# A change to a kernel

A Trainium2 kernel in raw Bass. Each change is traced through the code before it is run; then its result is given, and at the end why.

## The inputs

From the reference program:

~~~python
D_MODEL = 1024
BATCH = 1
SEQ = 512
DEPTH = 2
CHUNK = 64
N_MIXERS = 2
N_MLSTM = (DEPTH + 1) // 2
N_DIFF = DEPTH // 2
M_HEADS = 4
M_DK = D_MODEL // M_HEADS
M_DV = D_MODEL // M_HEADS
M_CONV = 4
M_IN_COLS = 2 * M_HEADS * M_DK + 2 * M_HEADS * M_DV + 2 * M_HEADS
D_HEADS = 8
D_HD = D_MODEL // (2 * D_HEADS)
D_VD = 2 * D_HD
D_IN_COLS = 3 * D_HEADS * D_VD
Q_BLOCK = 128
REL_BUCKETS = 32
REL_MAX_DIST = 128
D_FF = 2816
FFN_CONV = 3
LN_EPS = 1e-5
DEEPNORM_ALPHA = (2.0 * DEPTH) ** 0.25
DEEPNORM_BETA = (8.0 * DEPTH) ** -0.25
N_A = DEPTH // 2
N_B = DEPTH - N_A
N_VRES = max(N_A - 1, 0)
HEAD_DIM = 64
N_HEADS = D_MODEL // HEAD_DIM
D_FF_2 = 4 * D_MODEL
DECAY_LORA = 64
AAA_LORA = 64
MV_LORA = 32
GATE_LORA = 160
N_MOD = 6
NORM_EPS = 1e-6
GN_EPS = 64e-5
L2_EPS = 1e-12
_drawn_inputs = setup_inputs
def setup_inputs(seed=0):
    out = dict(first_inputs(seed))
    for name, value in second_inputs(seed + 1).items():
        if name != "x":
            out[name + "_2"] = value
    return out
def setup_inputs(seed=0):
    import zlib
    import numpy as np
    out = dict(_drawn_inputs(seed))
    spreads = {}
    factors = {'m_conv_b': 5.471,
     'm_norm_g': 8.0,
     'd_norm_g': 8.0,
     'f_conv_b': 4.06,
     'rw_w1_2': 8.0,
     'rw_w2_2': 8.0,
     'rw_kk_2': 4.665,
     'rw_ka_2': 4.245,
     'rw_lnw_2': 5.213,
     'rw_lnb_2': 8.0,
     'kv_norm_g_2': 8.0,
     'kv_mod_b_2': 8.0,
     'kv_kg_2': 8.0,
     'fx_qg_2': 8.0,
     'final_g_2': 2.73}
    for name, (base, spread) in spreads.items():
        noise = np.random.default_rng([zlib.crc32(name.encode()), seed]).standard_normal(out[name].shape)
        drawn = base * np.exp(spread * noise) if base else spread * noise
        out[name] = __import__('jax').numpy.asarray(drawn.astype(out[name].dtype))
    for name, factor in factors.items():
        out[name] = (out[name] * factor).astype(out[name].dtype)
    return out
~~~

## The kernel

This version passes the check below. Parts that the changes do not touch are left out, as marked.

~~~python
import math
from contextlib import ExitStack
import numpy as np
import concourse.bass as bass
from concourse import mybir
from concourse.alu_op_type import AluOpType as ALU
F32 = mybir.dt.float32
F32R = mybir.dt.float32r
ACT = mybir.ActivationFunctionType
AX = mybir.AxisListType.X
P = 128
D = 1024
S = 512
KT = D // P
# ... lines 15 to 17 left out
GN_EPS = 64e-5
# ... lines 19 to 27 left out
HD = 64
# ... lines 29 to 44 left out
    before = (row < col) & same
    core = [ident, flip, causal_q, causal_k]
    up = []
# ... lines 48 to 79 left out
class Signal:
    def __init__(self, nc, name):
        self.sem, self.name, self.n, self.named = nc.alloc_semaphore(name), name, 0, {}
    def up(self, *key):
        self.n += 1
        if key:
            self.mark(*key)
        return self.sem, 1
    def landed(self, *key):
        self.n += 16
        if key:
            self.mark(*key)
        return self.sem, 16
    def mark(self, *key):
        assert self.named.get(key, self.n) == self.n, key
        self.named[key] = self.n
class Quiet:
    def then_inc(self, sem, by):
        return self
QUIET = Quiet()
class Queue:
    def __init__(self, e, live):
        self.e, self.live, self.level = e, live, {}
    def wait_ge(self, signal, *key):
        if not self.live:
            return
        value = signal.named[key] if key else signal.n
        if value > self.level.get(signal.name, 0):
            self.level[signal.name] = value
            self.e.wait_ge(signal.sem, value)
# ... lines 110 to 115 left out
    def activation(self, out, in_, f, **kw):
        return self.e.activation(out, in_, f, **kw) if self.live else QUIET
    def tensor_tensor(self, out, a, b, op):
        return self.e.tensor_tensor(out, a, b, op) if self.live else QUIET
    def tensor_scalar(self, out, a, s1, s2, op0, op1=None):
        if not self.live:
            return QUIET
        if op1 is None:
            return self.e.tensor_scalar(out, a, s1, None, op0)
        return self.e.tensor_scalar(out, a, s1, s2, op0, op1)
# ... lines 126 to 131 left out
    def tensor_reduce(self, out, a, op, **kw):
        return self.e.tensor_reduce(out, a, AX, op, **kw) if self.live else QUIET
# ... lines 134 to 137 left out
    def reciprocal(self, out, a):
        return self.e.reciprocal(out, a) if self.live else QUIET
# ... lines 140 to 143 left out
    def dma_start(self, out, in_, scattered=False):
        return self.e.dma_start(out, in_, allow_slow_non_contiguous=scattered) if self.live else QUIET
class Arena:
    def __init__(self, nc, base, end):
        self.nc, self.top, self.end = nc, base, end
    def take(self, name, shape, dtype=F32):
        at = -(-self.top // 64) * 64
        size = 4
        for n in shape[1:]:
            size *= n
        self.top = at + size
        assert self.top <= self.end, (name, self.top - self.end)
        return self.nc.alloc_sbuf_tensor_at(name, shape, dtype, offset=at)
# ... lines 157 to 174 left out
class Net:
    def __init__(self, nc, ctx, args, out, scratch, gate_rows):
        self.nc, self.a, self.out, self.scratch, self.gate_rows = nc, args, out, scratch, gate_rows
        self.T, self.V = Signal(nc, "tensor_done"), Signal(nc, "vector_done")
        self.A, self.G = Signal(nc, "scalar_done"), Signal(nc, "pool_done")
        self.weights_in = [Signal(nc, f"weights_in{i}") for i in range(SLOTS)]
        self.ada_in = [Signal(nc, f"ada_in{i}") for i in range(2)]
        self.first_in = [[Signal(nc, f"first_in{b}{s}") for s in range(2)] for b in range(4)]
        self.ln_in = [Signal(nc, f"ln_in{n}") for n in range(4)]
        self.gates_out = Signal(nc, "gates_out")
        self.gates_in = Signal(nc, "gates_in")
        self.early_in = Signal(nc, "early_in")
        self.params_in = Signal(nc, "params_in")
# ... lines 188 to 193 stand in the diff
        self.bias_out = Signal(nc, "bias_out")
        self.bias_in = Signal(nc, "bias_in")
        self.buckets_in = Signal(nc, "buckets_in")
# ... lines 197 to 203 stand in the diff
        self.layout()
        self.linears()
    def layout(self):
        ar = self.ar = Arena(self.nc, -(-self.nc.sbuf_base // 64) * 64, self.nc.sbuf_usable_end)
        take = ar.take
# ... lines 209 to 214 left out
        self.ncols = sum(n for _, n in COLUMN_PARAMS)
# ... lines 216 to 222 left out
        self.small = take("small", [P, 96])
        self.fold, self.eps = self.small[:, 64:80], self.small[:, 80:82]
        self.X = take("x_natural", [P, TT, D])
        self.aring = take("ada_ring", [P, 2, 2048])
        self.aacc = take("ada_acc", [P, 512])
        weights = -(-ar.top // 64) * 64
        self.ring = take("weight_ring", [P, SLOTS, 2048])
        ar.top = weights
# ... lines 231 to 235 left out
        lin = ar.top
        self.first_w = take("first_ada", [P, 4, KT, 512])
        self.first_acc, self.rows = take("first_acc", [P, 3, 512]), take("param_rows", [P, 7, P])
        ar.top = lin
        self.d_hot, self.d_tab = take("d_hot", [32, ROWS]), take("d_tab", [32, A_HEADS])
        self.d_vals = take("d_vals", [A_HEADS, ROWS])
        ar.top = lin
        self.m_o = take("m_o", [P, TT, D])
        mix = ar.top
# ... lines 245 to 248 left out
        ar.top = base
# ... lines 250 to 254 left out
        ar.top = mix
# ... lines 256 to 263 left out
        ar.top = lin + 12 * 4096
        self.r_xn = [take(f"r_xn{t}", [P, D]) for t in range(2)]
        ar.top = lin + 18 * 4096
        ar.top = lin + 20 * 4096
        self.junk = take("squares_junk", [P, S])
        ar.top = lin + 18 * 4096
        self.r_wide = self.aring[:, 0, 0:D]
        self.r_xn += [take(f"r_xn{t}", [P, D]) for t in range(2, TT)]
        ar.top = lin
        self.d_lam = take("d_lam", [P, 4 * HD])
        ar.top = lin
        self.d_o = take("d_o", [P, TT, D])
        mix = ar.top
        self.d_qk, self.d_v = take("d_qk", [P, 16, S]), take("d_v", [P, TT, D])
        self.d_bias = take("d_bias", [P, A_HEADS * S])
        ar.top = base
# ... lines 280 to 283 left out
        ar.top = mix
        self.d_gain = take("d_gain", [P, KT])
        self.d_gb, self.d_ln, self.d_lnst = self.norm_tiles("d", lin + 17 * 4096 + 2048)
        ar.top = lin
        self.r_r, self.r_k, self.r_v = [take(n, [P, TT, D]) for n in ("r_r", "r_k", "r_v")]
        self.r_tw, self.r_ta, self.r_sg = take("r_tw", [65, S]), take("r_ta", [65, S]), take("r_sg", [P, 2, S])
        mix = ar.top
        self.r_u = take("r_u", [P, KT, S])
        ar.top = base
# ... lines 293 to 313 stand in the diff
            gb = take(f"g{layer}_gate_rows", [P, D])
            early = ar.top
            xn = take(f"g{layer}_xn", [P, TT, D])
            ar.top = early
            hid = [take(f"g{layer}_hidden_{x}", [P, 16, S], F32R) for x in ("high", "low")]
            self.g.append({"gb": gb, "xn": xn, "hid": hid, "relu": take(f"g{layer}_relu", [P, 4, S])})
        ar.top = lin
        self.x_k, self.x_v, self.x_q, self.x_gate = [take(n, [P, TT, D]) for n in ("x_k", "x_v", "x_q", "x_gate")]
        self.x_xn = [self.x_gate[:, t, :] for t in range(3)] + [self.x_q[:, 1, :]]
        self.x_f, self.x_fb, self.x_sm = take("x_f", [16, 2, S]), take("x_fb", [16, 1]), take("x_sm", [P, 192])
        self.x_gain, self.x_f2 = take("x_gain", [P, 2, HD]), take("x_cum_parts", [P, S])
        self.x_gw = self.gate_tiles("x", 16, 16)
        self.x_cum, self.x_cum_high = take("x_cum", [16, S]), take("x_cum_high", [16, S], F32R)
        ar.top = base
# ... lines 328 to 332 left out
        ar.top = lin + 4 * 4 * 4096
        self.x_gb = self.x_k[:, 0, :]
        ar.top = lin + 19 * 4096
        self.z_g = take("z_gain", [P, D])
    def gate_tiles(self, s, n, rows):
        take = self.ar.take
# ... lines 339 to 341 left out
        take = self.ar.take
# ... lines 343 to 360 left out
        lin = []
# ... lines 362 to 370 left out
        up, down = a["f_w_up"], a["f_w_down"]
# ... lines 372 to 402 left out
        self.lin = {x.name: x for x in lin}
        self.weights = [tile for x in lin for tile in x.tiles()]
        self.break_at = self.lin["r_out"].first
        after = {"r": "r_r", "m u": "m_qk", "m o u": "m_out", "f0": "f0_up0", "d u": "d_qk", "d o u": "d_out", "f1": "f1_up0",
                 "r o u": "r_out", "g0": "g0_up0", "x kv": "x_k", "x q": "x_q", "x o u": "x_out", "g1": "g1_up0"}
# ... lines 408 to 423 left out
    def join(self, q, own, tag):
        own.mark("join", tag)
# ... lines 426 to 434 left out
    def sync_program(self, sp):
        a = self.a
        sp.dma_start(self.ident_t[:], a["core_constants"]).then_inc(*self.core_in.landed("core"))
# ... lines 438 to 443 left out
        for name, dst, src, last in self.param_parts():
            if dst[0] > 0:
                sp.dma_start(self.rows[dst[1]:dst[2], dst[0], :], src).then_inc(*self.params_in.landed(*(("rows",) if last else ())))
        self.sp_linear(sp, "m_qk")
        sp.wait_ge(self.V, "first summed", 3)
        sp.dma_start(self.d_hot[:], a["bucket_onehot"]).then_inc(*self.buckets_in.landed())
        sp.dma_start(self.d_tab[:], a["rel_bias"]).then_inc(*self.buckets_in.landed("table"))
        for name in ("m_v", "m_o", "m_out", "f0_up0", "f0_dn0", "f0_up1", "f0_dn1", "d_qk", "d_v"):
            self.sp_linear(sp, name)
# ... lines 453 to 460 stand in the diff
        for name in ("g0_up0", "g0_dn0", "g0_up1", "g0_dn1", "x_k", "x_v", "x_q", "x_gate"):
            self.sp_linear(sp, name)
        self.sp_linear(sp, "x_out")
        for name in ("g1_up0", "g1_dn0", "g1_up1", "g1_dn1"):
            self.sp_linear(sp, name)
        out = self.out.rearrange("b (t p) d -> p (b t) d", p=P)
        for t in range(TT):
            sp.wait_ge(self.V, "z", t)
            sp.dma_start(out[:, t, :], self.X[:, t, :]).then_inc(*self.stored.landed())
# ... lines 470 to 483 left out
    def sp_first(self, sp, b):
        w = self.ada_blocks[b][0]
        for s in range(2):
            src = w[s * 512:(s + 1) * 512, :].rearrange("(k p) n -> p k n", p=P)
            sp.dma_start(self.first_w[:, b, 4 * s:4 * s + 4, :], src).then_inc(*self.first_in[b][s].landed("first"))
    def sp_weight(self, sp, w):
        _, src, nk, width = self.weights[w]
# ... lines 491 to 493 left out
        sp.dma_start(dst, src).then_inc(*self.weights_in[w % SLOTS].landed(w))
    def sp_linear(self, sp, name):
        L = self.lin[name]
        per = len(L.pieces)
        for i in range(L.turns):
            for w in range(L.first + i * per, L.first + (i + 1) * per):
                if w >= AHEAD:
                    self.sp_weight(sp, w)
            if i < len(L.ada):
                self.sp_ada(sp, L.ada[i])
    def sp_ada(self, sp, b):
        w = self.ada_blocks[b][0]
        for s in range(2):
# ... lines 507 to 510 left out
            sp.dma_start(dst, src).then_inc(*self.ada_in[s].landed(b))
    def act_split(self, a, w):
        _, _, nk, width = self.weights[w]
# ... lines 514 to 518 left out
    def dve_split(self, v, w):
        _, _, nk, width = self.weights[w]
# ... lines 521 to 611 left out
    def dve_ada_take(self, v, b):
        _, bias, at, _ = self.ada_blocks[b]
# ... lines 614 to 633 left out
    def act_gate_store(self, a, st):
# ... lines 635 to 637 left out
        a.dma_start(dst, self.mod[:, col:col + 8], True).then_inc(*self.gates_out.landed())
    def act_gate_load(self, a, st, tile):
        a.wait_ge(self.gates_out)
        src = self.gate_rows[list(GATES).index(st)].partition_broadcast(P)
        a.dma_start(tile, src).then_inc(*self.gates_in.landed(st))
# ... lines 643 to 646 left out
    def dve_modulate(self, v, st, col, g):
        self.modulated(v, col, 16)
        v.scalar_tensor_tensor(self.small[:, 0:8], self.mod[:, col + 8:col + 16], D ** 0.5, g, ALU.mult, ALU.mult).then_inc(
# ... lines 650 to 654 left out
    def pe_turn(self, pe, st, src, fs=range(KT)):
        for f in fs:
# ... lines 657 to 661 left out
            m.then_inc(*self.T.up("turned", st, f))
            self.free[b] = (self.A, "full", st, f)
    def act_turn(self, a, st, scale, bias, fs=range(KT)):
        for f in fs:
# ... lines 666 to 668 left out
            a.wait_ge(self.T, "turned", st, f)
# ... lines 670 to 685 left out
    def act_norm_rows(self, a, tiles, n):
        a.dma_start(tiles[0][:], self.row("ln_g")[n * D:(n + 1) * D].partition_broadcast(P)).then_inc(*self.ln_in[n].landed())
        a.dma_start(tiles[1][:], self.row("ln_b")[n * D:(n + 1) * D].partition_broadcast(P)).then_inc(*self.ln_in[n].landed("rows"))
    def dve_residual(self, v, name, st, gates, alpha, lnst=None, follow=None):
        L = self.lin[name]
        v.wait_ge(self.gates_in, st)
# ... lines 692 to 736 left out
    def dve_ln_var(self, v, st, lnst, t):
        v.wait_ge(self.V)
        v.bn_aggr(lnst[:, t, 12:14], lnst[:, t, 0:12]).then_inc(*self.V.up("var", st, t))
    def dve_ln_shift(self, v, st, lnst, t):
        mean, rstd, shift = [lnst[:, t, j:j + 1] for j in (12, 14, 15)]
        v.wait_ge(self.A, "dev", st, t)
        v.reciprocal(rstd, rstd).then_inc(*self.V.up())
# ... lines 744 to 749 left out
    def act_ln_dev(self, a, st, lnst, t):
        a.wait_ge(self.V, "var", st, t)
        a.activation(lnst[:, t, 14:15], lnst[:, t, 13:14], ACT.Sqrt, bias=self.eps[:, 0:1]).then_inc(*self.A.up("dev", st, t))
# ... lines 753 to 758 left out
    def dve_ln_rows(self, v, st, tiles, n, t, turned):
        x = self.X[:, t, :]
        v.wait_ge(self.T, "turned", turned, KT - 1)
# ... lines 762 to 766 left out
    def pe_turn_late(self, pe, st, src, ready):
        for ts_, fs in ((range(TT - 1), range(4)), (range(TT - 1), range(4, KT)), ((TT - 1,), range(KT))):
            for f in fs:
# ... lines 770 to 775 left out
                if t == TT - 1:
                    m.then_inc(*self.T.up("turned", st, f))
                    self.free[b] = (self.A, "full", st, f)
    def pe_gates(self, pe, s, bank, rows, tiles):
        _, high, low = tiles
# ... lines 781 to 788 left out
    def dve_gate_parts(self, v, s, parts, tiles):
# ... lines 790 to 793 left out
        v.wait_ge(self.stage_in, "gate w", s)
# ... lines 795 to 807 left out
    def dve_inv_sqrt(self, v, key, val, scale, eps):
        v.wait_ge(self.V)
        v.tensor_scalar(val, val, scale, eps, ALU.mult, ALU.add).then_inc(*self.V.up("var", key))
        v.wait_ge(self.A, "dev", key)
        v.reciprocal(val, val).then_inc(*self.V.up("rsqrt", key))
    def act_inv_sqrt(self, a, key, val):
        a.wait_ge(self.V, "var", key)
        a.activation(val, val, ACT.Sqrt).then_inc(*self.A.up("dev", key))
    def act_squares(self, a, name, i, t):
        a.wait_ge(self.V, "x", name, i, t)
        a.wait_ge(self.A)
        a.activation(self.junk[:], self.X[:, t, i * 512:(i + 1) * 512], ACT.Square,
                     accum_out=self.small[:, 24 + 4 * i + t:25 + 4 * i + t]).then_inc(*self.A.up("squares", name, i, t))
    def dve_rms_eps(self, v, name):
# ... lines 822 to 824 left out
        v.tensor_scalar(first, first, D * NORM_EPS, None, ALU.add).then_inc(*self.V.up("first half", name))
    def dve_rms(self, v, st, t):
        ss = self.small[:, 16 + t:17 + t]
        v.wait_ge(self.A, "dev", st, t)
        v.reciprocal(ss, ss).then_inc(*self.V.up("rms", st, t))
# ... lines 830 to 834 left out
    def act_rms_dev(self, a, st, name, t):
# ... lines 836 to 838 left out
        a.activation(self.small[:, 16 + t:17 + t], self.small[:, 28 + t:29 + t], ACT.Sqrt, bias=self.small[:, 24 + t:25 + t]).then_inc(
            *self.A.up("dev", st, t))
    def act_normed(self, a, st, xn, t):
        a.wait_ge(self.V, "rms", st, t)
        a.activation(xn(t), self.X[:, t, :], ACT.Copy, scale=self.small[:, 16 + t:17 + t]).then_inc(*self.A.up("normed", st, t))
# ... lines 844 to 847 left out
    def act_loads(self, a):
        for name, dst, src, last in self.param_parts():
            if dst[0] == 0:
                a.dma_start(self.rows[dst[1]:dst[2], 0, :], src).then_inc(*self.early_in.landed())
        self.early_in.mark("rows")
        a.dma_start(self.X[:], self.a["x"].rearrange("b (t p) d -> p (b t) d", p=P)).then_inc(*self.x_in.landed("x"))
# ... lines 854 to 867 left out
    def pe_first(self, pe):
        pe.wait_ge(self.core_in, "core")
        pe.wait_ge(self.early_in, "rows")
# ... lines 871 to 880 left out
        pe.wait_ge(self.x_in, "x")
# ... lines 882 to 892 left out
    def pe_params(self, pe):
        pe.wait_ge(self.params_in, "rows")
# ... lines 895 to 926 left out
    def dve_first(self, v):
        v.memset(self.ones[:], 1.0).then_inc(*self.V.up("ones"))
        v.memset(self.eps[:, 0:1], LN_EPS).then_inc(*self.V.up())
        v.memset(self.eps[:, 1:2], D * NORM_EPS).then_inc(*self.V.up())
# ... lines 931 to 958 left out
    def dve_first_take(self, v, b, bank):
        _, bias, at, _ = self.ada_blocks[b]
# ... lines 961 to 971 left out
    def act_m_loads(self, a):
        w = self.a["m_w_in"][0][:, 4 * D:4 * D + 8]
        a.dma_start(self.m_gw[0][:], w.rearrange("(k p) n -> p k n", p=P)).then_inc(*self.stage_in.landed())
# ... lines 975 to 1107 left out
    def pe_m_cell(self, pe):
        _, _, _, G, R, t0 = self.m_rows()
        width, _ = self.m_widths()
# ... lines 1111 to 1154 left out
    def act_m_cell(self, a):
# ... lines 1156 to 1160 left out
        for h in range(M_HEADS):
            if h + 1 < M_HEADS:
                self.act_m_prepare(a, h + 1)
            for t in range(TT):
                a.wait_ge(self.V, "m x", h, t)
                a.wait_ge(self.A)
                a.activation(self.m_junk[:], self.m_hn[:, t % 2, :], ACT.Square,
                             accum_out=self.m_sm[:, 16 + h + 4 * t:17 + h + 4 * t]).then_inc(*self.A.up("m sq", h, t))
# ... lines 1169 to 1186 left out
    def dve_m_cell(self, v):
# ... lines 1188 to 1193 left out
        for h in range(M_HEADS):
# ... lines 1195 to 1203 left out
            for t in range(TT):
# ... lines 1205 to 1213 left out
                v.reciprocal(den, den).then_inc(*self.V.up())
                x, o = self.m_hn[:, t % 2, :], self.m_o[:, t, h * M_D:(h + 1) * M_D]
                v.wait_ge(self.V)
                if h or t >= 2:
                    v.wait_ge(self.A, "m sq", h if t >= 2 else h - 1, (t - 2) % 4)
# ... lines 1219 to 1222 left out
        v.wait_ge(self.A, "m sq", M_HEADS - 1, TT - 1)
# ... lines 1224 to 1231 left out
        before = "d" if l else "m"
# ... lines 1233 to 1273 left out
    def dve_ffn_up(self, v, l, name, off, rows=None):
        f, L = self.f[l], self.lin[name]
        for i in range(L.turns):
# ... lines 1277 to 1280 left out
            for b in range(4):
                acc = f["g" if b >= 2 else "a"][:, b % 2, :]
                w, _ = self.f_column(l, i, off, b)
# ... lines 1284 to 1306 left out
        before, tiles = ("d", self.d_ln) if l else ("m", self.m_ln)
# ... lines 1308 to 1316 left out
    def dve_r_behind(self, v, t):
# ... lines 1318 to 1323 left out
        v.wait_ge(self.A, "dev", "f1", t)
        v.reciprocal(rstd, rstd).then_inc(*self.V.up())
# ... lines 1326 to 1329 left out
    def act_r_normed(self, a, t):
# ... lines 1331 to 1333 left out
        a.activation(self.r_wide[:], self.X[:, t, :], ACT.Square, accum_out=self.small[:, 24 + t:25 + t]).then_inc(*self.A.up())
        a.wait_ge(self.A)
        a.activation(self.small[:, 16 + t:17 + t], self.small[:, 24 + t:25 + t], ACT.Sqrt, bias=self.eps[:, 1:2]).then_inc(
# ... lines 1337 to 1348 left out
    def act_diff(self, a):
# ... lines 1350 to 1356 left out
        a.dma_start(self.d_lam[:], self.row("d_lambda").partition_broadcast(P)).then_inc(*self.lambda_in.landed("rows"))
        a.wait_ge(self.V, "rows", "f0", TT - 1)
        skew = bass.AP(tensor=self.scratch.tensor, offset=0, ap=[[1, P], [ROWS, A_HEADS], [1, S]])
        a.dma_start(self.d_bias[:].rearrange("p (h j) -> p h j", h=A_HEADS), skew).then_inc(*self.bias_in.landed("skewed"))
# ... lines 1361 to 1364 left out
        a.activation(self.small[:, 84:86], self.small[:, 84:86], ACT.Exp).then_inc(*self.A.up("d lam"))
# ... lines 1366 to 1400 left out
    def dve_d_lambda(self, v):
        lam = lambda j: self.d_lam[:, j * HD:(j + 1) * HD]
        v.wait_ge(self.lambda_in, "rows")
        for j in (0, 2):
            v.tensor_tensor(lam(j), lam(j), lam(j + 1), ALU.mult).then_inc(*self.V.up())
            v.wait_ge(self.V)
            v.tensor_reduce(self.small[:, 84 + j // 2:85 + j // 2], lam(j), ALU.add).then_inc(*self.V.up())
# ... lines 1408 to 1433 left out
    def pe_d_turned(self, pe, g):
# ... lines 1435 to 1440 left out
        m.then_inc(*self.T.up("d turned", g))
# ... lines 1442 to 1452 left out
    def act_diff_heads(self, a):
        sm = self.d_sm
        self.act_d_queries(a, 0)
        for g in range(D_UNITS + 3):
            if g < D_UNITS:
                h, i = divmod(g, TT)
                n, z = (i + 1) * P, g % 3
                for c in range(2):
# ... lines 1461 to 1463 left out
                    a.activation(self.d_p[:, z, c, 0:n], self.bank[2 * z + c][:, 0:n], ACT.Exp, bias=sm[:, 8 + 2 * z + c:9 + 2 * z + c],
                                 accum_out=sm[:, 16 + 2 * z + c:17 + 2 * z + c]).then_inc(*self.A.up("d exp", g, c))
                if i == 1 and h + 1 < A_HEADS:
                    self.act_d_queries(a, h + 1)
            if 2 <= g < D_UNITS + 2:
                u = g - 2
                n = (u % TT + 1) * P
                a.wait_ge(self.T, "d turned", u)
# ... lines 1472 to 1478 left out
    def act_d_square(self, a, g):
# ... lines 1480 to 1482 left out
        a.activation(self.d_junk[:], self.d_o[:, i, h * A_VD:(h + 1) * A_VD], ACT.Square,
                     accum_out=self.d_sm[:, 32 + h + 8 * i:33 + h + 8 * i]).then_inc(*self.A.up("d sq", g))
    def act_d_queries(self, a, h):
        if h >= 2:
            a.wait_ge(self.T, "d scores", 4 * h - 5, 1)
        a.activation(self.d_qh[:, h % 2, :], self.d_qk[:, h, :], ACT.Copy, scale=HD ** -0.5).then_inc(*self.A.up("d queries", h))
# ... lines 1489 to 1492 left out
    def dve_diff_heads(self, v):
        sm, lam = self.d_sm, self.small[:, 84:87]
        self.dve_d_keys(v, 0)
        for g in range(D_UNITS + 3):
# ... lines 1497 to 1507 left out
            if 1 <= g <= D_UNITS:
# ... lines 1509 to 1513 left out
                v.reciprocal(rc, sm[:, 16 + 2 * z:18 + 2 * z]).then_inc(*self.V.up())
                v.wait_ge(self.V)
                v.tensor_tensor(rc[:, 1:2], rc[:, 1:2], lam[:, 2:3], ALU.mult).then_inc(*self.V.up())
                if u >= 2:
                    v.wait_ge(self.T, "d turned", u - 2)
# ... lines 1519 to 1527 left out
        v.wait_ge(self.A, "d sq", D_UNITS - 1)
# ... lines 1529 to 1537 left out
    def r_linears(self):
        return (0, "r_r", self.r_r), (2, "r_k", self.r_k), (3, "r_v", self.r_v)
    def r_mix(self, v, j, f, out):
        diff = self.r_v[:].rearrange("p t (h s) -> p (t h) s", h=2)
        mu = self.cols["rw_mu_2"][:, 8 * j + f:8 * j + f + 1]
        return v.scalar_tensor_tensor(out, diff[:, f, :], mu, self.r_u[:, f, :], ALU.mult, ALU.add)
    def pe_rwkv(self, pe):
# ... lines 1545 to 1547 left out
        pe.wait_ge(self.stage_in, "r in")
        for j, parts in self.r_loras():
            for b, (w, n0, n, out, fn) in enumerate(parts):
                pe.wait_ge(*self.free[4 + b])
                for f in range(KT):
                    pe.wait_ge(self.V, "r mix", j, f)
                    m = pe.matmul(self.bank[4 + b][0:n, :], w[:, f, n0:n0 + n], self.r_xj[:, f, :], f == 0, f == KT - 1)
                m.then_inc(*self.T.up("r lora", j, b))
                self.free[4 + b] = (self.A, "r lora", j, b)
        self.join(pe, self.T, "r lin start")
        for j, name, dst in self.r_linears():
            self.pe_linear_t(pe, name, self.u, self.A, u=name)
# ... lines 1560 to 1566 stand in the diff
                pe.matmul(self.bank[b][:], self.r_sg[:, 0, t * P:(t + 1) * P], self.r_g2a[:, c], True, False)
                pe.matmul(self.bank[b][:], self.r_sg[0:32, 1, t * P:(t + 1) * P], self.r_g2b[:, c], False, True).then_inc(
                    *self.T.up("r gate", t, h))
                self.free[b] = (self.V, "r gated", t, h)
        self.join(pe, self.T, "r gated")
        self.pe_turn(pe, "r o u", lambda t: self.r_r[:, t, :])
        self.pe_linear_t(pe, "r_out", self.u, self.V, u="r o u")
    def act_rwkv(self, a):
        cut = lambda n: self.a[n][0].rearrange("(k p) n -> p k n", p=P)
        a.dma_start(self.r_w1[:], cut("rw_w1_2")).then_inc(*self.stage_in.landed())
        a.dma_start(self.r_a1[:], cut("rw_a1_2")).then_inc(*self.stage_in.landed())
        a.dma_start(self.r_g1[:], cut("rw_g1_2")).then_inc(*self.stage_in.landed("r in"))
        sc, sh = self.modulation(MOD_W["mod_w0"])
        a.wait_ge(self.V, "scales", "r u")
        for f in (0, 2, 4, 6):
            a.wait_ge(self.T, "turned", "r", f)
# ... lines 1583 to 1590 left out
        self.act_r_high(a, "r_r", None, range(KT))
        for (j, name, dst), after in zip(mixes, mixes[1:] + (None,)):
# ... lines 1593 to 1598 left out
                self.act_r_high(a, after[1], name, range(4))
            self.act_r_evict(a, name, 1, dst)
            if after:
                self.act_r_high(a, after[1], name, range(4, KT))
        self.act_gate_store(a, "g0")
# ... lines 1604 to 1611 stand in the diff
            self.act_split(a, w)
        self.act_turn(a, "r o u", None, None)
        self.act_residual(a, "r_out", lambda t: self.act_normed_behind(a, "g0", "r_out", lambda t: self.g[0]["xn"][:, t, :], t),
                          lambda t: self.act_squares(a, "r_out", 0, t))
    def dve_rwkv(self, v):
        sc, sh = self.modulation(MOD_W["mod_w0"])
        v.wait_ge(self.T, "turned", "r", KT - 1)
        v.memset(self.r_tw[64:65, :], 1.0).then_inc(*self.V.up())
        v.memset(self.r_ta[64:65, :], 1.0).then_inc(*self.V.up())
        for f in (1, 3, 5, 7):
            v.wait_ge(self.T, "turned", "r", f)
            v.tensor_scalar(self.r_u[:, f, :], self.bank[self.turn_bank("r", f)][:], sc[:, f:f + 1], sh[:, f:f + 1], ALU.mult, ALU.add).then_inc(
                *self.V.up("kept", f))
        diff = self.r_v[:].rearrange("p t (h s) -> p (t h) s", h=2)
# ... lines 1626 to 1631 left out
        before = None
        for j, parts in self.r_loras():
# ... lines 1634 to 1636 left out
            for f in range(KT):
                self.r_mix(v, j, f, self.r_xj[:, f, :]).then_inc(*self.V.up("r mix", j, f))
# ... lines 1639 to 1641 left out
        for (j, name, dst), after in zip(mixes, mixes[1:] + (None,)):
# ... lines 1643 to 1651 left out
        for t in range(TT):
            for h in range(2):
                c = slice(512 * h, 512 * h + 512)
                v.wait_ge(self.T, "r gate", t, h)
                v.tensor_tensor(self.r_r[:, t, c], self.r_r[:, t, c], self.bank[2 * t + h][:], ALU.mult).then_inc(
# ... lines 1657 to 1692 left out
    def wkv_tiles(self):
        ring = self.aring[:].rearrange("p a n -> p (a n)")
        tiles = [ring[:, j * 512:(j + 1) * 512] for j in range(8)]
        take = iter(tiles + self.w_tiles)
# ... lines 1697 to 1699 left out
        w.SGM, w.AV, w.LC, w.E1, w.E2, w.E3, w.E4, w.KKn, w.KM = [next(take) for _ in range(9)]
# ... lines 1701 to 1706 left out
        w.Y, w.QT, w.MT, w.NC, w.tmp = [next(take) for _ in range(5)]
        cst = self.w_cst
        w.upto, w.same, w.both = cst[:, 0:P], cst[:, P:2 * P], cst[:, 2 * P:3 * P]
        w.up = [cst[:, 3 * P + l * CH:3 * P + (l + 1) * CH] for l in range(6)]
        w.stack, w.chunk = cst[:, 6 * P:6 * P + HD], cst[:, 6 * P + HD:6 * P + HD + 2]
        w.n2, w.mu, w.var = sm[:, 32:40], sm[:, 40:48], sm[:, 48:56]
        return w
# ... lines 1714 to 1723 stand in the diff
        self.sp_wkv_states(sp, 7)
    def sp_wkv_vectors(self, sp, p):
        col = slice(p * P, (p + 1) * P)
        if p:
            sp.wait_ge(self.V, "w vectors", p - 1)
            sp.wait_ge(self.G, "w bonus", p - 1)
        for j, n in enumerate(("rw_kk_2", "rw_ka_2", "rw_rk_2")):
            sp.dma_start(self.w_par[:, j, :], self.row(n)[col].partition_broadcast(P)).then_inc(*self.wkv_par_in.landed())
        self.wkv_par_in.mark(p)
        if p:
            sp.wait_ge(self.T, "w lora", p - 1)
        for j, (n, n0) in enumerate((("rw_w2_2", "rw_w0_2"), ("rw_a2_2", "rw_a0_2"))):
            sp.dma_start(self.w_wa[0:64, j, :], self.a[n][0][:, col]).then_inc(*self.wkv_wa_in.landed())
            sp.dma_start(self.w_wa[64:65, j, :], self.a[n0][:, col]).then_inc(*self.wkv_wa_in.landed())
        self.wkv_wa_in.mark(p)
    def sp_wkv_states(self, sp, p):
        if p:
            sp.wait_ge(self.V, "w stored", p - 1)
        for j, n in enumerate(("rw_lnw_2", "rw_lnb_2")):
            src = self.row(n)[p * P:(p + 1) * P].partition_broadcast(P)
            sp.dma_start(self.w_lnp[:, j, :], src).then_inc(*self.wkv_ln_in.landed())
        self.wkv_ln_in.mark(p)
    def windows(self, vectors, inverse, states):
        NV, NI, NS = 16, 33, 16
        window((vectors(0), NV))
        window((vectors(1), NV), (inverse(0), NI))
        for w in range(1, 7):
            window((states(w - 1), NS), (inverse(w), NI), (vectors(w + 1), NV))
        window((states(6), NS), (inverse(7), NI))
# ... lines 1753 to 1775 stand in the diff
        o = w.sets[p % 2]
        yield
        pe.wait_ge(self.wkv_wa_in, p)
        for b in (2, 3):
            if b in self.free:
# ... lines 1781 to 1812 left out
    def act_w_vectors(self, a, w, p):
# ... lines 1814 to 1847 left out
        a.activation(quarters(o["V"]), self.r_v[:, :, p * P:(p + 1) * P], ACT.Copy).then_inc(*self.A.up())
# ... lines 1849 to 1851 left out
    def dve_w_vectors(self, v, w, p):
# ... lines 1853 to 1858 left out
        v.wait_ge(self.wkv_par_in, p)
# ... lines 1860 to 1866 left out
        v.tensor_reduce(n2, groups(KM), ALU.add).then_inc(*self.V.up("w n2", p))
# ... lines 1868 to 1877 left out
        v.reciprocal(n2, n2).then_inc(*self.V.up())
        v.wait_ge(self.V)
        v.tensor_tensor(groups(KKn), groups(KKn), each(n2), ALU.mult).then_inc(*self.V.up())
# ... lines 1881 to 1907 left out
        v.tensor_copy(o["KT"], self.bank[3][:]).then_inc(*self.V.up("w KT", p))
        v.wait_ge(self.G, "w bonus", p)
        v.tensor_reduce(o["bonus"], groups(w.E3), ALU.add).then_inc(*self.V.up("w vectors", p))
# ... lines 1911 to 1930 left out
    def pe_w_inverse(self, pe, w, p):
        o = w.sets[p % 2]
        V = quarters(o["V"])
# ... lines 1934 to 2002 left out
        for h, hd in enumerate(w.heads):
# ... lines 2004 to 2007 left out
            for t, c, at in blocks:
# ... lines 2009 to 2011 left out
                turned = self.bank[0 if c.start else 5]
# ... lines 2013 to 2028 left out
    def act_w_inverse(self, a, w, p):
# ... lines 2030 to 2056 left out
        for _ in range(4):
# ... lines 2058 to 2061 left out
        a.activation(w.Y.rearrange("p (t h d) -> p h t d", t=TT, h=2),
                     self.bank[4][:].rearrange("p (h t d) -> p h t d", h=2, t=TT), ACT.Copy).then_inc(*self.A.up("w Y", p))
        yield
    def dve_w_inverse(self, v, w, p):
# ... lines 2066 to 2088 left out
                    v.tensor_tensor(hd["T"], hd["T"], chunks(self.bank[h][:, 0:TT * CH]), ALU.add).then_inc(*self.V.up("w t", p, h, l))
# ... lines 2090 to 2093 left out
        for _ in range(4):
# ... lines 2095 to 2098 left out
        v.tensor_tensor(w.MT.rearrange("p (c d) -> p c d", c=8), w.stack.unsqueeze(1).to_broadcast([P, 8, HD]),
                        o["decay"].unsqueeze(2).to_broadcast([P, 8, HD]), ALU.mult).then_inc(*self.V.up("w dm", p))
        for _ in range(4):
# ... lines 2102 to 2132 left out
        for _ in range(9):
            yield
    def pe_w_states(self, pe, w, p):
        mt = w.MT.rearrange("p (c d) -> p c d", c=8)
        S_all = self.w_sall
        for c in range(8):
# ... lines 2139 to 2141 left out
            else:
                pe.wait_ge(self.V, "w nc", p, 1)
                pe.wait_ge(self.A, "w Y", p)
            pe.wait_ge(*self.free[b])
            for h in range(2):
                m = pe.matmul(self.bank[b][hs(h), 0:HD], mt[hs(h), c, :], S_all[hs(h), c, :], True, True)
# ... lines 2148 to 2153 left out
        for c in range(8):
            t, half = divmod(c, 2)
            for h in range(2):
                oc = t * P + HD * h
                m = pe.matmul(self.bank[4 + h][hs(half), oc:oc + HD], w.QT[hs(h), t * P + HD * half:t * P + HD * half + HD],
                              S_all[hs(h), c, :], True, True)
        m.then_inc(*self.T.up("w q", p))
        self.free[4], self.free[5] = (self.V, "w y", p, 0), (self.V, "w y", p, 1)
        for _ in range(6):
            yield
    def act_w_states(self, a, w, p):
# ... lines 2165 to 2177 stand in the diff
        o = w.sets[p % 2]
        Y, tmp, S_all = w.Y, w.tmp, self.w_sall
        nt = w.NC.rearrange("p (c d) -> p c d", c=8)
        wide = lambda j: self.w_lnp[:, j, :].unsqueeze(1).to_broadcast([P, TT, P])
        v.wait_ge(self.V)
        v.tensor_tensor(groups(tmp), groups(o["V"]), each(o["bonus"]), ALU.mult).then_inc(*self.V.up("w tmp", p))
        for c in range(8):
            v.wait_ge(self.T, "w st", p, c)
            v.tensor_tensor(S_all[:, c + 1, :], self.bank[4 + c % 2][:, 0:HD], nt[:, c, :], ALU.add).then_inc(*self.V.up("w s", p, c))
# ... lines 2187 to 2189 left out
        v.wait_ge(self.A, "w Y", p)
        for h in range(2):
            y = quarters(Y)[:, :, hs(h)]
            v.tensor_tensor(y, y, quarters(self.bank[4 + h][:])[:, :, hs(h)], ALU.add).then_inc(*self.V.up("w y", p, h))
        v.wait_ge(self.V)
        v.tensor_reduce(w.mu, groups(Y), ALU.add).then_inc(*self.V.up())
        v.wait_ge(self.V)
        v.tensor_scalar(w.mu, w.mu, -1.0 / HD, None, ALU.mult).then_inc(*self.V.up())
        yield
        v.wait_ge(self.V)
# ... lines 2200 to 2215 stand in the diff
    def pool_w_states(self, g, w, p):
        for _ in range(14):
            yield
    def pe_mlp(self, pe, l):
        st = f"g{l}"
# ... lines 2221 to 2225 left out
    def act_mlp(self, a, l):
        st, g = f"g{l}", self.g[l]
        base = MOD_W["mod_w0"] + 48 * l
        self.act_gate_load(a, st, g["gb"][:])
# ... lines 2230 to 2233 left out
        for h in range(2):
            up = f"{st}_up{h}"
            for i in range(4):
                for b in range(4):
# ... lines 2238 to 2240 left out
                    elif h:
# ... lines 2242 to 2297 left out
    def act_fox(self, a):
        a.dma_start(self.x_gw[0][:], self.a["kv_w_2"][:, 2 * D:2 * D + 16].rearrange("(k p) n -> p k n", p=P)).then_inc(
            *self.stage_in.landed())
        a.dma_start(self.x_fb[:], self.a["kv_fb_2"].rearrange("(p o) -> p o", o=1)).then_inc(*self.stage_in.landed())
        a.dma_start(self.x_gain[:, 0, :], self.row("fx_qg_2").partition_broadcast(P)).then_inc(*self.stage_in.landed())
        a.dma_start(self.x_gain[:, 1, :], self.row("kv_kg_2").partition_broadcast(P)).then_inc(*self.stage_in.landed("gate w", "x"))
# ... lines 2304 to 2316 left out
        sq = self.stage[:].rearrange("p a s -> p (a s)")
        for t in range(TT):
            if t:
                a.wait_ge(self.V, "x k sum", t - 1)
            a.activation(sq, self.x_k[:, t, :], ACT.Square).then_inc(*self.A.up("x k sq", t))
# ... lines 2322 to 2332 left out
    def dve_fox(self, v):
# ... lines 2334 to 2342 left out
        for t in range(TT):
            v.wait_ge(self.A, "x k sq", t)
            v.tensor_reduce(sm[:, 64 + 16 * t:80 + 16 * t], self.stage[:].rearrange("p a (g d) -> p (a g) d", d=HD),
                            ALU.add).then_inc(*self.V.up("x k sum", t))
        for i in range(2):
            self.dve_ahead_all(v, "x_q", i)
            self.dve_ahead(v, "x_q", i, 1)
            for t in range(TT):
                x, sq = self.x_q[:, t, i * 512:(i + 1) * 512], self.stage[:, t % 2, :]
                v.wait_ge(self.A, "got", "x_q", i, t)
                v.wait_ge(self.V)
                v.tensor_tensor(sq, x, x, ALU.mult).then_inc(*self.V.up())
                v.wait_ge(self.V)
                v.tensor_reduce(sm[:, i * 8 + 16 * t:i * 8 + 16 * t + 8], sq.rearrange("p (g d) -> p g d", d=HD), ALU.add).then_inc(
# ... lines 2357 to 2375 left out
    def dve_forget(self, v):
# ... lines 2377 to 2396 left out
        v.tensor_scalar(self.x_gain[:, 0, :], self.x_gain[:, 0, :], HD ** -0.5, None, ALU.mult).then_inc(*self.V.up())
# ... lines 2398 to 2408 left out
    def pe_x_turned(self, pe, p):
# ... lines 2410 to 2416 left out
        m.then_inc(*self.T.up("x turned", p))
# ... lines 2418 to 2449 left out
    def act_fox_heads(self, a):
        self.act_x_taken(a, 0)
        for g in range(X_UNITS + 2):
            if g < X_UNITS:
# ... lines 2454 to 2459 left out
                a.activation(self.x_p[:, g % 3, 0:n], self.bank[g % 3][:, 0:n], ACT.Exp, bias=self.x_sm[:, 128 + g % 3:129 + g % 3],
                             accum_out=self.x_sm[:, 132 + g % 8:133 + g % 8]).then_inc(*self.A.up("x exp", g))
# ... lines 2462 to 2469 left out
    def act_x_taken(self, a, p):
        a.wait_ge(self.T, "x turned", p)
# ... lines 2472 to 2477 left out
    def dve_x_queries(self, v, p):
        if p:
            v.wait_ge(self.T, "x turned", p - 1)
# ... lines 2481 to 2485 left out
        v.tensor_tensor(flat, flat, self.x_gain[:, 0, :].unsqueeze(1).to_broadcast([P, 8, HD]), ALU.mult).then_inc(*self.V.up("x qn", p))
    def pool_x_keys(self, g, p):
        if p:
            g.wait_ge(self.T, "x turned", p - 1)
# ... lines 2490 to 2494 left out
        g.tensor_tensor(flat, flat, self.x_gain[:, 1, :].unsqueeze(1).to_broadcast([P, 8, HD]), ALU.mult).then_inc(*self.G.up("x kn", p))
    def dve_x_taken(self, v, p):
        v.wait_ge(self.T, "x turned", p)
# ... lines 2498 to 2504 left out
    def dve_fox_heads(self, v):
# ... lines 2506 to 2510 left out
        for g in range(X_UNITS + 3):
# ... lines 2512 to 2522 left out
            if g >= 3:
# ... lines 2524 to 2528 left out
                v.reciprocal(rc, sm[:, 132 + u % 8:133 + u % 8]).then_inc(*self.V.up())
# ... lines 2530 to 2533 left out
    def act_final(self, a):
        a.dma_start(self.z_g[:], self.row("final_g_2").partition_broadcast(P)).then_inc(*self.stage_in.landed("final"))
    def dve_final(self, v):
        v.wait_ge(self.stage_in, "final")
        v.tensor_scalar(self.z_g[:], self.z_g[:], D ** 0.5, None, ALU.mult).then_inc(*self.V.up())
# ... lines 2539 to 2589 left out
def groups(tile):
    return tile.rearrange("p (g d) -> p g d", d=HD)
# ... lines 2592 to 2611 left out
    core, wkv, onehot = shape_constants()
    arrays = dict(inputs)
    arrays.update(core_constants=core, wkv_constants=wkv, bucket_onehot=onehot)
# ... lines 2615 to 2631 left out
~~~

## The check

Each version is built for the chip and then run in the instruction-level simulator with its race detector on. The run must end, and the outputs must be finite and agree with the reference within bounds. A version can fail by a data race, a semaphore race, a deadlock, NaN or inf, wrong values, a read of memory that it has not written, or a refusal by the build. The simulator fills memory that was never written with NaN and refuses most reads of bytes that still belong to an earlier tile.

## Change 1, to the kernel above

~~~diff
--- before.py
+++ after.py
@@ -188,6 +188,8 @@
         self.core_in = Signal(nc, "core_in")
         self.x_in = Signal(nc, "x_in")
         self.stage_in = Signal(nc, "stage_in")
+        self.wkv_const_in = Signal(nc, "wkv_const_in")
+        self.wkv_gate_in = Signal(nc, "wkv_gate_in")
         self.wkv_par_in = Signal(nc, "wkv_par_in")
         self.wkv_wa_in = Signal(nc, "wkv_wa_in")
         self.wkv_ln_in = Signal(nc, "wkv_ln_in")
@@ -197,7 +199,7 @@
         self.lambda_in = Signal(nc, "lambda_in")
         self.stored = Signal(nc, "stored")
         self.signals = [self.T, self.V, self.A, self.G, *self.weights_in, *self.ada_in, *sum(self.first_in, []), *self.ln_in,
-                        self.gates_out, self.gates_in, self.early_in, self.params_in, self.core_in, self.x_in, self.stage_in, self.wkv_par_in,
+                        self.gates_out, self.gates_in, self.early_in, self.params_in, self.core_in, self.x_in, self.stage_in, self.wkv_const_in, self.wkv_gate_in, self.wkv_par_in,
                         self.wkv_wa_in, self.wkv_ln_in, self.bias_out, self.bias_in, self.buckets_in,
                         self.lambda_in, self.stored]
         self.bank = [ctx.enter_context(nc.psum_tensor(f"bank{i}", [P, 512], F32)) for i in range(8)]
@@ -293,21 +295,21 @@
         self.r_xj = take("r_xj", [P, KT, S])
         self.r_w1, self.r_a1, self.r_g1 = take("r_w1", [P, KT, 64]), take("r_a1", [P, KT, 64]), take("r_g1", [P, KT, 160])
         assert ar.top <= lin
-        ar.top = weights
+        ar.top = lin + 18 * 4096
         self.w_cst = take("w_const", [P, 6 * P + HD + 2])
         self.w_par, self.w_lnp, self.w_wa = take("w_par", [P, 3, P]), take("w_lnp", [P, 2, P]), take("w_wa", [65, 2, P])
         self.w_sall, self.w_sm = take("w_states", [P, 9, HD]), take("w_sm", [P, 96])
-        low_part = min(28, (lin - ar.top) // 4 // S)
+        ar.top = weights
+        low_part = 28
         self.w_low_tiles = take("w_tiles", [P, low_part, S])
+        self.w_sq = take("w_squares", [P, S])
+        self.r_g2a, self.r_g2b = take("r_g2a", [P, D]), take("r_g2b", [32, D])
         assert ar.top <= lin
         ar.top = mix
         self.w_art, self.w_g = take("w_art", [P, 2, TT, 2, P]), take("w_g", [P, 2, 2, TT, 2, CH])
         self.w_tiles = [self.w_low_tiles[:, j, :] for j in range(low_part)]
-        if low_part < 28:
-            high_tiles = take("w_tiles_high", [P, 28 - low_part, S])
-            self.w_tiles += [high_tiles[:, j, :] for j in range(28 - low_part)]
         ar.top = mix
-        self.r_g2a, self.r_g2b, self.r_gb = take("r_g2a", [P, D]), take("r_g2b", [32, D]), take("r_gate_rows", [P, D])
+        self.r_gb = take("r_gate_rows", [P, D])
         self.g = []
         for layer in range(2):
             ar.top = lin
@@ -453,8 +455,12 @@
         self.sp_linear(sp, "d_out")
         for name in ("f1_up0", "f1_dn0", "f1_up1", "f1_dn1"):
             self.sp_linear(sp, name)
-        for name in ("r_r", "r_k", "r_v"):
-            self.sp_linear(sp, name)
+        self.sp_linear(sp, "r_r")
+        sp.wait_ge(self.T, "turned", "r", KT - 1)
+        sp.dma_start(self.w_cst[:], a["wkv_constants"]).then_inc(*self.wkv_const_in.landed("w const"))
+        self.sp_wkv_vectors(sp, 0)
+        self.sp_linear(sp, "r_k")
+        self.sp_linear(sp, "r_v")
         self.sp_wkv(sp)
         self.joined(sp, "r wkv end")
         self.sp_linear(sp, "r_out")
@@ -1560,7 +1566,7 @@
         self.join(pe, self.T, "r wkv start")
         self.pe_wkv(pe)
         self.join(pe, self.T, "r wkv end")
-        pe.wait_ge(self.stage_in, "r g2")
+        pe.wait_ge(self.wkv_gate_in, "r g2")
         for t in range(TT):
             for h in range(2):
                 b, c = 2 * t + h, slice(512 * h, 512 * h + 512)
@@ -1604,8 +1610,6 @@
         self.join(a, self.A, "r wkv start")
         self.act_wkv(a)
         self.join(a, self.A, "r wkv end")
-        a.dma_start(self.r_g2a[:], self.a["rw_g2_2"][0, 0:P, :]).then_inc(*self.stage_in.landed())
-        a.dma_start(self.r_g2b[:], self.a["rw_g2_2"][0, P:160, :]).then_inc(*self.stage_in.landed("r g2"))
         self.act_gate_load(a, "r", self.r_gb[:])
         self.join(a, self.A, "r gated")
         for w in (self.break_at, self.break_at + 1):
@@ -1714,10 +1718,7 @@
     def sp_wkv(self, sp):
         self.joined(sp, "r wkv start")
         for p in range(8):
-            if p == 0:
-                self.sp_wkv_vectors(sp, 0)
-                self.sp_wkv_vectors(sp, 1)
-            elif p + 1 < 8:
+            if p + 1 < 8:
                 self.sp_wkv_vectors(sp, p + 1)
             if p:
                 self.sp_wkv_states(sp, p - 1)
@@ -1753,23 +1754,24 @@
         window((states(7), NS))
     def pe_wkv(self, pe):
         w = self.wkv_tiles()
-        pe.wait_ge(self.stage_in, "w const")
+        pe.wait_ge(self.wkv_const_in, "w const")
         self.windows(lambda p: self.pe_w_vectors(pe, w, p), lambda p: self.pe_w_inverse(pe, w, p),
                      lambda p: self.pe_w_states(pe, w, p))
     def act_wkv(self, a):
         w = self.wkv_tiles()
-        a.dma_start(self.w_cst[:], self.a["wkv_constants"]).then_inc(*self.stage_in.landed("w const"))
+        a.dma_start(self.r_g2a[:], self.a["rw_g2_2"][0, 0:P, :]).then_inc(*self.wkv_gate_in.landed())
+        a.dma_start(self.r_g2b[:], self.a["rw_g2_2"][0, P:160, :]).then_inc(*self.wkv_gate_in.landed("r g2"))
         self.windows(lambda p: self.act_w_vectors(a, w, p), lambda p: self.act_w_inverse(a, w, p),
                      lambda p: self.act_w_states(a, w, p))
     def dve_wkv(self, v):
         w = self.wkv_tiles()
         v.memset(self.w_sall[:, 0, :], 0.0).then_inc(*self.V.up())
-        v.wait_ge(self.stage_in, "w const")
+        v.wait_ge(self.wkv_const_in, "w const")
         self.windows(lambda p: self.dve_w_vectors(v, w, p), lambda p: self.dve_w_inverse(v, w, p),
                      lambda p: self.dve_w_states(v, w, p))
     def pool_wkv(self, g):
         w = self.wkv_tiles()
-        g.wait_ge(self.stage_in, "w const")
+        g.wait_ge(self.wkv_const_in, "w const")
         self.windows(lambda p: self.pool_w_vectors(g, w, p), lambda p: self.pool_w_inverse(g, w, p),
                      lambda p: self.pool_w_states(g, w, p))
     def pe_w_vectors(self, pe, w, p):
@@ -2165,13 +2167,10 @@
         for _ in range(10):
             yield
         a.wait_ge(self.V, "w centred", p)
-        for g in range(8):
-            a.wait_ge(self.A)
-            a.activation(self.small[:, 0:64], groups(w.Y)[:, g, :], ACT.Square, accum_out=w.var[:, g:g + 1]).then_inc(*self.A.up())
-        self.A.mark("w sq", p)
-        yield
+        a.activation(self.w_sq[:], w.Y, ACT.Square).then_inc(*self.A.up("w sq", p))
+        for _ in range(4):
+            yield
         self.act_inv_sqrt(a, ("w", p), w.var)
-        yield
         yield
         yield
     def dve_w_states(self, v, w, p):
@@ -2200,16 +2199,21 @@
         v.tensor_tensor(groups(Y), groups(Y), each(w.mu), ALU.add).then_inc(*self.V.up("w centred", p))
         yield
         v.wait_ge(self.A, "w sq", p)
-        self.dve_inv_sqrt(v, ("w", p), w.var, 1.0 / HD, GN_EPS)
+        v.tensor_reduce(w.var, groups(self.w_sq[:]), ALU.add).then_inc(*self.V.up())
+        v.wait_ge(self.V)
+        v.tensor_scalar(w.var, w.var, 1.0 / HD, GN_EPS, ALU.mult, ALU.add).then_inc(*self.V.up("var", ("w", p)))
+        yield
+        yield
+        yield
+        v.wait_ge(self.A, "dev", ("w", p))
+        v.reciprocal(w.var, w.var).then_inc(*self.V.up())
         v.wait_ge(self.V)
         v.tensor_tensor(groups(Y), groups(Y), each(w.var), ALU.mult).then_inc(*self.V.up())
-        yield
         v.wait_ge(self.wkv_ln_in, p)
         v.wait_ge(self.V)
         v.tensor_tensor(quarters(Y), quarters(Y), wide(0), ALU.mult).then_inc(*self.V.up())
         v.wait_ge(self.V)
         v.tensor_tensor(quarters(Y), quarters(Y), wide(1), ALU.add).then_inc(*self.V.up())
-        yield
         v.wait_ge(self.V)
         v.tensor_tensor(self.r_r[:, :, p * P:(p + 1) * P], quarters(Y), quarters(tmp), ALU.add).then_inc(*self.V.up("w stored", p))
         yield
~~~

### Trace

1. Hunks in order.
- Signals: `wkv_const_in` and `wkv_gate_in` are made and entered in `self.signals`.
- Layout: `w_cst`, `w_par`, `w_lnp`, `w_wa`, `w_sall`, `w_sm` move from `weights` to `lin + 18 * 4096`. At `weights` stand 28 tiles, `w_squares`, `r_g2a`, `r_g2b`. The high-tile branch goes; `r_gb` starts at `mix`.
- SP: after `r_r` come a wait on `"turned", "r", KT - 1`, the constants DMA and `sp_wkv_vectors(sp, 0)`, then `r_k`, `r_v`.
- PE: the g2 wait changes semaphore.
- ACT: the two g2 loads leave the place after `"r wkv end"`.
- `sp_wkv`: the p == 0 special case goes.
- Four WKV programs: constants waits renamed; g2 loads open `act_wkv`.
- `act_w_states`: eight accumulating squares become one into `w_sq`; yields change.
- `dve_w_states`: a reduce into `w.var`, an expanded inverse root, yields moved.

2. Addresses above `lin`. `r_r`, `r_k`, `r_v` take 3 x 16384 = 49152 bytes, `lin` to `lin + 12*4096`. `r_tw` and `r_ta` are 2048 each, `r_sg` 4096, so `mix = lin + 14*4096`. `r_u` is 16384 and ends at `lin + 18*4096`. `w_art` is 2*4*2*128*4 = 8192; `w_g`, with CH = 64 (six `w.up` slices fill 3P columns), is 2*2*4*2*64*4 = 8192. Both end exactly where `w_cst` begins. No overlap with `r_u`, `w_art` or `w_g`.

3. The moved group, from `lin + 73728`: `w_cst` 834*4 = 3336, next at 3392; `w_par` to 4928; `w_lnp` to 5952; `w_wa` to 6976; `w_sall` to 9280; `w_sm` to 9664. `r_xn` 2 and 3 cover offsets 0 to 8192, `squares_junk` 8192 to 10240. The early DMAs write only `w_cst`, `w_par`, `w_wa`, so they stay below 6976, inside the `r_xn` bytes.

4. Can SP overwrite `r_xn` while TensorE still reads it? The transposes of `"r"` are its readers, and SP issues `sp.wait_ge(self.T, "turned", "r", KT - 1)` first. The increment rides on the matmul itself, and matmuls complete in program order, so f = 0..7 are all read by then. The ACT writes preceded those reads by semaphore.

5. Does other live data sit there during `r_r` to `r_v`? `d_ln` starts at `lin + 17.5*4096`, but its bytes are shared with `r_xn` 2, so its use had to end before those were normed. `dve_ln_rows` reads `d_ln` after the `"f1"` turn. Where the f1 row tiles stand is in lines left out, so that residue stays open. `r_wide` is in `aring`.

6. `w_sall` and `w_sm` reach into the junk. First write is `v.memset(self.w_sall[:, 0, :], 0.0)`, in `dve_wkv`, after `"r wkv start"`. The next junk write is `act_squares` for `r_out`, after `"r wkv end"` and `"r gated"`. The joins separate both, as far as their printed names show; the body of `join` is left out.

7. Could SP's new wait stall the thing it waits for? The turn needs X and `r_xn`, and follows the f1 weights, all issued earlier. `r_k` and `r_v` weights are needed after it. `r_r` weights come before the wait, and freeing slots for them needs only f1 and `r_r` matmuls. No cycle.

8. `sp_wkv` by hand. Vectors(0) has no waits and is already issued. p = 0: vectors(1), which waits on `"w vectors", 0` and `"w lora", 0`. p = 1: vectors(2), states(0). p = 6: vectors(7), states(5). p = 7: states(6). Then states(7). Same sequence of increments as before, so `mark(p)` values hold: `wkv_par_in` 48 per p, `wkv_wa_in` 64 per p.

9. Semaphores: `wkv_const_in` gets one DMA, 16; PE, DVE and Pool wait for 16. `wkv_gate_in` gets two, 32; PE waits on `"r g2"` = 32, the full count of both. Both counts disagree with nothing. ACT had no printed wait for constants before either; whether it reads them is in lines left out.

10. Low region: 28*2048 + 2048 + 4096 + 4096 = 67584 bytes from `weights`; the old group plus 28 tiles was 67008. The room to `lin` depends on SLOTS and lines 231 to 235, so the total cannot be formed. The assertion `ar.top <= lin` would refuse it.

11. Can `r_out` weights overwrite g2? SP starts `r_out` after `"r wkv end"`, while PE reads `r_g2a` in the gating. `r_g2a` starts at `weights + 59392`. The ring is SLOTS*8192, so seven slots (57344) stay clear and eight would hit. The region at `base` needs 16384 + 2048 + 2048 + 5120 = 25600 below `lin` beside the ring. With about 84 KiB above `lin` and X, `aring` and small tiles below `weights`, eight slots look too many for the roughly 208 KiB the Trainium skill's SBUF page gives as usable. Not provable from printed lines, but likely clear. The operand `u` is next rewritten by `act_turn` and `dve_turn` for `"r o u"`, after `"r gated"`.

12. g2 loads at WKV start: they land over bytes of the linear operands, issued after ACT's `"r wkv start"` join. No tile of `wkv_tiles` shares them, since 28 tiles end at 57344 and `w_sq` at 59392. `r_gb` at `mix` covers `w_art` and is loaded after `"r wkv end"`.

13. `w_sq`, p = 0: ACT waits `"w centred", 0`, writes, raises `"w sq"`; DVE waits for it, then reduces [P, 8, 64] to [P, 8]. All 512 columns are written. p = 1: ACT rewrites after `"w centred", 1`, which DVE raises after its reduce of p = 0. p = 7 is the same.

14. `w.var`: reduce, `v.wait_ge(self.V)`, then `tensor_scalar` in place raising `("var", ("w", p))`. `act_inv_sqrt` waits on that key, roots in place, raises `("dev", ("w", p))`; DVE waits on that, takes the reciprocal, waits V, multiplies. Each same-engine read-after-write has its wait, as the VectorE page demands. The value is sum/64 + GN_EPS, as before. A hidden waiter on `"rsqrt"` would lose its key; the printed multiply used a plain V wait.

15. Yields: ACT had 10 + 1 + 3 = 14, now 10 + 4 + 2 = 16, with NS = 16. DVE gains three and loses two. ACT squares at slice 11 and roots at slice 15; DVE issues var at about slice 12 and waits for dev at about 15. Could an inverse step on ACT wait for `"w stored"` between slices 12 and 15 and close a cycle? The `w.Y` write is the last slice of 33 in `act_w_inverse`, later than 14/16 of the window. That ordering keeps it clear; its wait is in lines left out.

16. Weighing: no printed line gives a failure. Residues are the unseen space total and slot count, then the window order. The riskiest new access is the constants DMA over `r_xn` 2, closed by `sp.wait_ge(self.T, "turned", "r", KT - 1)`. The forecast is that the version passes.

Verdict before the run: it passes the check (chance of passing: 77 in 100).

### Result

The version passed the check. It also gave the right result on a Trainium2 chip.

## Why change 1 passed

A near version failed with a data race:

~~~text
RaceCondition: Single-core race (core 0)
WRITE(u_low_63) without proper synchronization with prior op WRITE(r_gate_rows_152) that updates gates_in to 80, but this WRITE only waited on gates_in >= 64. The prior op is SDMA packets on HWDGE queue of Activation (qActDynamicHW) engines 0,1,2,3,4,5,6,7,8,9,10,11,12,13,14,15 (#36 on engine 0).
Prior Instruction I-19127 : ACT DMACopy wait:S[gates_out]>=112 out=[dt.float32@r_gate_rows_152_set:[[1024, 128], [1, 1024]]] in=[dt.float32@gate_rows_set+4096:[[0, 128], [1, 1024]]] queue=qActDynamicHW mode=Copy oob_is_err=True cce_op=AluOpType.bypass single_packet=False ant_dge_precooked=True  update:S[gates_in]+=16
[cut]
~~~

From that version to this one:

~~~diff
--- before.py
+++ after.py
@@ -304,9 +304,11 @@
         self.w_low_tiles = take("w_tiles", [P, low_part, S])
         self.w_sq = take("w_squares", [P, S])
-        self.r_g2a, self.r_g2b, self.r_gb = take("r_g2a", [P, D]), take("r_g2b", [32, D]), take("r_gate_rows", [P, D])
+        self.r_g2a, self.r_g2b = take("r_g2a", [P, D]), take("r_g2b", [32, D])
         assert ar.top <= lin
         ar.top = mix
         self.w_art, self.w_g = take("w_art", [P, 2, TT, 2, P]), take("w_g", [P, 2, 2, TT, 2, CH])
         self.w_tiles = [self.w_low_tiles[:, j, :] for j in range(low_part)]
+        ar.top = mix
+        self.r_gb = take("r_gate_rows", [P, D])
         self.g = []
         for layer in range(2):
@@ -1609,4 +1611,5 @@
         self.act_wkv(a)
         self.join(a, self.A, "r wkv end")
+        self.act_gate_load(a, "r", self.r_gb[:])
         self.join(a, self.A, "r gated")
         for w in (self.break_at, self.break_at + 1):
@@ -1759,5 +1762,4 @@
         a.dma_start(self.r_g2a[:], self.a["rw_g2_2"][0, 0:P, :]).then_inc(*self.wkv_gate_in.landed())
         a.dma_start(self.r_g2b[:], self.a["rw_g2_2"][0, P:160, :]).then_inc(*self.wkv_gate_in.landed("r g2"))
-        self.act_gate_load(a, "r", self.r_gb[:])
         self.windows(lambda p: self.act_w_vectors(a, w, p), lambda p: self.act_w_inverse(a, w, p),
                      lambda p: self.act_w_states(a, w, p))
~~~

The tightest place is the low region below `lin`, where early WKV loads share bytes with the linear operands. In the near version `r_gb` followed `r_g2b` there, and `act_gate_load(a, "r", self.r_gb[:])` ran at the start of `act_wkv`. The message names that DMA (I-19127), raising `gates_in` to 80, and a write of `u_low_63` that had only waited for 64. The only printed wait for the "r" gate rows is `v.wait_ge(self.gates_in, st)` in `dve_residual`. It evidently did not cover that write.

Here `r_gb` is taken at `mix`, above `lin`, clear of the low region that held the raced bytes. It now covers the first 4096 bytes of `w_art`, so its load stands after `self.join(a, self.A, "r wkv end")`.

The g2 tiles stay low and are still loaded early. They differ in having an early waiter: `pe.wait_ge(self.wkv_gate_in, "r g2")` precedes the gating matmuls, and the "r o u" turn follows `"r gated"`, so likely any later operand write is ordered behind both DMAs. The constants DMA over `r_xn` is closed by SP's wait on `"turned", "r", KT - 1`.

The deciding rule comes from the message: a DMA write and a later write of the same bytes need proper synchronization, such as a wait that covers the DMA's full increment.

The trace in hindsight. The forecast was right. Steps 11 and 12 carry the decision: g2 is read before the operand is rewritten, and `r_gb` at `mix` is loaded after `"r wkv end"`. Step 11 spent most of its care on ring slots and did not state that PE's wait on `wkv_gate_in` also orders the later overwrite, which is the point the near version lacked for `gates_in`. Steps 5, 6, 10, 11, 14 and 15 rested partly on left-out lines: row tiles, the body of `join`, the space total, slot count, a hidden `"rsqrt"` waiter and window order. The result settles that the build accepts the space, that no wait cycle or missing key arises, and that the simulator finds no race; the chip run gave the right result.

To carry over. When a load is moved earlier into bytes that another tile will reuse, find the wait on that load's own semaphore that precedes the reuse; a wait placed only before the loaded data's consumer may come too late.
